# A change to a kernel

A Trainium2 kernel in raw Bass. Each change is traced through the code before it is run; then its result is given, and at the end why.

## The inputs

From the reference program:

~~~python
D_MODEL = 1024
BATCH = 1
SEQ = 512
DEPTH = 2
CTX_LEN = 256
GRID_W = 64
BLOCK = 128
WINDOW = 128
ROPE_BASE = 10000.0
EPS = 1e-6
NEG_INF = -1e30
H_A = 8
HKV_A = 2
G_A = H_A // HKV_A
HD_A = 64
SCALE_A = HD_A ** -0.5
H_B = 8
Q_LORA = 384
KV_LORA = 256
NOPE_B = 64
ROPE_B = 32
V_B = 64
SCALE_B = (NOPE_B + ROPE_B) ** -0.5
W_C = 512
CONV_K = 3
W_BRANCH = 512
IN_SIZES = (H_A * HD_A, HKV_A * HD_A, HKV_A * HD_A, W_BRANCH,
            Q_LORA, KV_LORA, ROPE_B, W_BRANCH,
            W_C, W_C, W_C, W_BRANCH,
            D_MODEL, D_MODEL, D_MODEL)
D_IN = sum(IN_SIZES)
HEAD_DIM = 64
Q_BLOCK = 128
NEG_BIG = -1e30
F_MIN = 1e-6
A_HEADS = 6
A_KV_HEADS = 2
ROPE_THETA = 10000.0
B_HEADS = 4
B_KEY_DIM = 64
B_CHUNK = 64
C_HEADS = 6
C_KV_HEADS = 2
C_BRANCHES = ((128, 1), (512, 4), (2048, 16))
D_FF = 2816
CONV_W = 3
A_W = A_HEADS * HEAD_DIM
B_W = B_HEADS * HEAD_DIM
B_K = B_HEADS * B_KEY_DIM
C_W = C_HEADS * HEAD_DIM
MIX_W = A_W + B_W + C_W
IN_W = sum(SPLITS)
def setup_inputs(seed=0):
    out = dict(first_inputs(seed))
    for name, value in second_inputs(seed + 1).items():
        if name != "x":
            out[name + "_2"] = value
    return out
def setup_inputs(seed=0):
    import zlib
    import numpy as np
    out = dict(_drawn_inputs(seed))
    spreads = {}
    factors = {'sink': 8.0,
     'g_qa': 8.0,
     'g_kva': 8.0,
     'b_ada_2': 2.681,
     'norm_g_2': 4.975,
     'a_q_norm_2': 8.0,
     'a_k_norm_2': 8.0,
     'b_out_norm_2': 8.0,
     'c_q_norm_2': 8.0,
     'c_k_norm_2': 8.0,
     'conv_b_2': 7.842}
    for name, (base, spread) in spreads.items():
        noise = np.random.default_rng([zlib.crc32(name.encode()), seed]).standard_normal(out[name].shape)
        drawn = base * np.exp(spread * noise) if base else spread * noise
        out[name] = jnp.asarray(drawn.astype(out[name].dtype))
    for name, factor in factors.items():
        out[name] = (out[name] * factor).astype(out[name].dtype)
    return out
~~~

## The kernel

This version passes the check below. Parts that the changes do not touch are left out, as marked.

~~~python
import numpy as np
import concourse.bass as bass
from concourse import mybir
from contextlib import ExitStack
F32 = mybir.dt.float32
F32R = mybir.dt.float32r
I32 = mybir.dt.int32
ALU = mybir.AluOpType
ACT = mybir.ActivationFunctionType
AX = mybir.AxisListType
P = 128
DM = 1024
KD = DM // P
SEQ = 512
CTX = 256
NT = SEQ + CTX
NXB = SEQ // P
NTB = NT // P
DEPTH = 2
# ... lines 20 to 22 left out
IN1 = dict(qa=0, ka=512, va=640, za=768, qlb=1280, kvlb=1664, krb=1920, zb=1952,
           bc=2464, cc=2976, uc=3488, zc=4000, g0=4512, g1=5536, g2=6560)
Z1 = ("za", "zb", "zc")
HEADS_A, HEADS_B = 8, 8
# ... lines 27 to 64 left out
    for name, key, source, start, n in rows:
# ... lines 66 to 80 left out
    ident = np.eye(P, dtype=np.float32)
    ones = np.ones((P, P), np.float32)
    blocks = np.kron(np.eye(2, dtype=np.float32), np.ones((64, 64), np.float32))
# ... lines 84 to 102 left out
    after = np.where(k <= q, 0.0, NEG).astype(np.float32)
# ... lines 104 to 137 left out
    def up(self, sem, key=None):
        n = self.count[sem.name] = self.count.get(sem.name, 0) + 1
        if key is not None:
            assert (sem.name, key) not in self.events, (sem.name, key)
            self.events[sem.name, key] = n
        return sem, 1
    def at(self, sem, key):
        if sem.name.startswith("evacuated"):
            return self.events["use", key]
        return self.known[sem.name, key] if self.known else 1
    def slot(self, key):
        return self.events["slot", key]
def program(nc, D, out, known, stop=None):
    led = Ledger(known)
    up, at = led.up, led.at
    ctx = ExitStack()
    with ctx:
        BASE = 16544
        ctx.enter_context(nc.sbuf_tensor("arena", [P, int(ARENA_KB * 256)], F32))
        def place(name, shape, kb, dt=F32):
            return nc.alloc_sbuf_tensor_at(name, shape, dt, offset=BASE + int(kb * 1024))
        XT = place("XT", [P, KD, NT], 0)
        R0 = 24
        HH = place("HH", [P, KD, NT], R0, F32R)
        HL = place("HL", [P, KD, NT], R0 + 24, F32R)
# ... lines 163 to 165 left out
        MA = R0 + 48
# ... lines 167 to 170 left out
        NRAW, NWS = 3, 2
# ... lines 172 to 175 left out
        CK = RAWK + 34
        VEC = place("VEC", [P, VCOLS], CK)
        CK += VCOLS * 4 / 1024
        CONST = place("CONST", [P, 7 * P], CK)
        CK += 7 * P * 4 / 1024
        ROPE = place("ROPE", [P, 4 * SEQ], CK)
        ROPEK = CK
        CK += 8
        ident, ones, blockones, rot_a, rot_32, mask_prev, mask_next = (CONST[:, i * P:(i + 1) * P] for i in range(7))
        cos_a, sin_a, cos_b, sin_b = (ROPE[:, i * SEQ:(i + 1) * SEQ] for i in range(4))
        SINK = place("SINK", [P, DEPTH * HEADS_A], CK); CK += .0625
# ... lines 187 to 195 left out
        SMALL = place("SMALL", [P, 64], CK); CK += .25
        epsb = place("epsb", [P, 8], CK); CK += .0625
# ... lines 198 to 225 left out
        KVNH = place("KVNH", [P, 2, NT], MA + 18, F32R)
        KVNL = place("KVNL", [P, 2, NT], MA + 24, F32R)
        KR = place("KR", [P, NT], MA + 30)
        QA = place("QA", [P, 4, NT], MA + 33)
        KA = place("KA", [P, NT], MA + 45)
        VA = place("VA", [P, NTB, P], MA + 48)
        QLRAW = place("QLRAW", [P, 5, NT], MA + 51)
# ... lines 233 to 239 stand in the diff
        PTA = [[place(f"PTA{i}{h}", [P, 640], MA + 66 + 5 * i + 2.5 * h) for h in range(2)] for i in range(2)]
        TAPE = place("TAPE", [P, 640], MA + 76)
        QS = place("QS", [P, HEADS_B, NT], MA + 48)
        KS = [place(f"KS{h}", [P, NT], MA + kb) for h, kb in enumerate((0, 3, 6, 9, 12, 15, 45))] + [KR]
        QRP = place("QRP", [P, 2, NT], MA + 72)
        T1 = place("T1", [P, SEQ], MA + 78)
        VB = place("VB", [P, NTB, 512], MA + 72)
        YUB = place("YUB", [P, 4, NT], MA + 48)
        PRS = [[place(f"PRS{i}{h}", [P, NT], RAWK + 12 + 4 * i + 8 * h) for h in range(2)] for i in range(NWS)]
        PT = [[place(f"PT{i}{h}", [P, NT], MA + 18 + 6 * i + 3 * h) for h in range(2)] for i in range(2)]
# ... lines 250 to 299 left out
        TB2 = place("TB2", [P, SEQ], R0 + 62)
# ... lines 301 to 310 stand in the diff
        split_value = sem("split_value")
# ... lines 312 to 318 left out
        x_in = [sem(f"x_in{tb}") for tb in range(NTB)]
# ... lines 320 to 345 left out
        def pair_probs(eng, a, l, n, h):
            key = (a, l, n, "s")
            if h == 1 and a == "a":
                eng.wait_ge(evacuated[led.slot(key)], at(evacuated[led.slot(key)], key))
            else:
                eng.wait_ge(probs_ready, at(probs_ready, (a, l, n, h)))
        probs_slot = {}
# ... lines 353 to 360 left out
        def ring_count():
            return sum(1 for u in units if u[2] and u[3] not in SPARE_TILES)
# ... lines 363 to 377 left out
        def latent_probs(l, n, h):
            return PRS[probs_slot[l]][h] if n % 2 else GV[h]
# ... lines 380 to 388 left out
        def vec(name, key, i=0):
            c = COLUMN[name, key] + i
            return VEC[:, c:c + 1]
        def segs(T):
            return [(0, SEQ)] if T == SEQ else [(0, SEQ), (SEQ, CTX)]
        def tokens(l):
            return NT if l == 0 else SEQ
# ... lines 396 to 404 left out
        def window_units(l):
            got = []
            for j in range(HEADS_A // 2):
                for qb in range(NTB if l == 0 else NXB):
                    own, after = [(SEQ, CTX)], []
                    if qb < NXB:
                        first = max(qb - 1, 0)
                        own = [(first * P, (qb - first + 1) * P), (SEQ, CTX)]
                        after = [((qb + 1) * P, P)] if qb < NXB - 1 else []
                    tape = 0 if 0 < qb < NXB else P
                    got.append((j, qb, own + after, tape))
            return got
        def window_keys(unit):
            return sum(n for _, n in unit[2])
# ... lines 419 to 476 left out
        def entry_units(norm):
            _, l, _, i = norm
# ... lines 479 to 505 left out
                    (QX, KX, 3, 0), (q[1], KX, 3, 1)]
# ... lines 507 to 513 stand in the diff
                    if group[0] % 4 == held[0]:
                        group[0] += 1
                    g = group[0] % 4
                    group[0] += 1
                led.events["slot", key] = g
                if uses[g]:
                    pe.wait_ge(evacuated[g], uses[g])
                if other_half[g]:
                    sem, read = other_half[g]
                    pe.wait_ge(sem, at(sem, read))
# ... lines 524 to 530 stand in the diff
                led.events["use", key] = uses[g]
            def reserve(key, loads, spare=None, after=None):
                slot = ring_count() % NWS if spare is None else spare
# ... lines 534 to 536 left out
            def take(key, loads, spare=None, after=None):
                tiles, n_split = reserve(key, loads, spare, after)
                pe.wait_ge(w_low, n_split)
                return tiles
            def given_back(key):
                led.events["unit_used", key] = led.count[product_ready.name]
            def channels(ps, unit, kt, c0, width, H, L, T, k0=0, first=True, last=True, stride=P, new=None,
                         midway=None, tokens0=0):
                wh, wl = unit
                spans = segs(T) if tokens0 == 0 else [(0, T)]
                for k in range(kt):
                    if midway is not None and k == kt // 2:
                        midway()
                    if new is not None:
                        pe.wait_ge(low_done(new(k0 + k)), at(low_done(new(k0 + k)), new(k0 + k)))
# ... lines 552 to 559 left out
            def token_major(ps, unit, kt, width, H, L, tb, off=0, stride=P):
                wh, wl = unit
                for k in range(kt):
                    w = [x[:, k * stride:k * stride + width] for x in (wh, wl)]
                    for i, (a, b) in enumerate(((H, w[0]), (H, w[1]), (L, w[0]))):
                        ins = nc.tensor.matmul(ps[:, off:off + width], a[:, k, tb * P:(tb + 1) * P], b,
                                               start=k == 0 and i == 0, stop=k == kt - 1 and i == 2)
                return ins
            def w_in1(key, l, col):
                return take(key, [("w_in", l * DM, KD, col, P, P)])
            def gemm1(l, name, j, col, T, new=None, pieces=None, piece=64, midway=None):
                unit = w_in1((l, name, j), l, col) if pieces is None else \
                    take((l, name, j), [("w_in", l * DM, KD, c, piece, P, piece * i) for i, c in enumerate(pieces)])
                ps = open_group((l, name, j))
                channels(ps, unit, KD, 0, P, HH, HL, T, new=new, midway=midway).then_inc(
                    *up(product_ready, (l, name, j)))
                given_back((l, name, j))
# ... lines 577 to 842 left out
            def got(key):
                g = led.slot(key)
                pe.wait_ge(evacuated[g], at(evacuated[g], key))
# ... lines 846 to 906 left out
            def z_load(l, b, j):
                cols = [IN1["za"] + j * 64, IN1["za"] + (j + 4) * 64] if b == 0 else \
                    [IN1["zb"] + j * P, IN1["zb"] + j * P + 64]
                return [("w_in", l * DM, KD, c, 64, P, 64 * i) for i, c in enumerate(cols)]
# ... lines 911 to 939 left out
            def first_layer(l):
# ... lines 941 to 946 left out
                for j in range(4):
                    midway = None
                    if l and j == 0:
                        midway = lambda: block_sums((0, "postc"), dve_step, (6, 7), (4, 5))
                    if l and j == 3:
                        midway = lambda: block_spread((l, "prec"), (4, 5))
# ... lines 953 to 965 left out
                rotate_a(l, 1)
                gemm1(l, "krb", 0, None, NT, pieces=[IN1["krb"]] * 4, piece=32)
                latent_sum(l, "kvlb", 2, NT)
                rotate_a(l, 2)
# ... lines 970 to 986 stand in the diff
                    for name in ("cc", "uc", "bc"):
                        gemm1(l, name, j, IN1[name] + j * P, T)
                    gemm1(l, "zc", j, IN1["zc"] + j * P, T)
# ... lines 990 to 994 left out
            def outputs_by_part():
# ... lines 996 to 1001 left out
                for m in range(KD):
                    midway = None
                    if m == 0:
                        midway = lambda: block_sums((0, "post"), dve_step, (7,), (0, 1, 2, 3))
                    if m == 5:
                        held[0] = None
                        midway = lambda: block_sums((1, "pre"), pool_step, (7,), (0, 1, 2, 3))
                    ps = open_group((0, "oc", m))
                    channels(ps, held_units[m], KD, 0, P, MH, ML, CTX, midway=midway, tokens0=SEQ).then_inc(
# ... lines 1011 to 1024 left out
            def qr_load(l, t):
                order = sorted(range(4 * t, 4 * t + 4), key=rope_group)
                return [("w_qb", l * 384, 3, head * 96 + 64, 32, P, 32 * i) for i, head in enumerate(order)]
            def latent_projections(l, T, first):
# ... lines 1029 to 1039 left out
                for t in range(2):
                    unit = take((l, "wq", t), [("w_qb", l * 384, 3, (4 * t + i) * 96, 64, 256, 64 * i) for i in range(4)])
                    for j in (2 * t, 2 * t + 1):
                        ps = open_group((l, "q", j))
                        channels(ps, unit, 3, P * (j % 2), P, QNH, QNL, T, stride=256).then_inc(
# ... lines 1045 to 1047 left out
                    given_back((l, "wq", t))
                unit = take((l, "wk"), [("w_kvb", l * 256, 2, head * P, 64, 512, 64 * head) for head in range(HEADS_B)])
                for j in range(4):
                    ps = open_group((l, "k", j))
# ... lines 1052 to 1067 stand in the diff
                        got((l, "q", j))
                        got((l, "k", j))
                        if j % 2 == 0:
                            pe.wait_ge(to_pe, at(to_pe, (l, "qr", j // 2)))
                            pe.wait_ge(pool_out, at(pool_out, (l, "empty", j // 2)))
                        if j == 0:
                            pe.wait_ge(to_pe, at(to_pe, (l, "kr", "kept")))
                    qs = slice(qb * P, (qb + 1) * P)
                    for h in range(2):
                        half, c = open_group(("B", l, n, "s", h), h), 0
                        for start, m in keys:
                            ins = nc.tensor.matmul(half[:, c:c + m], QS[:, 2 * j + h, qs], KS[2 * j + h][:, start:start + m],
                                                   start=True, stop=True)
                            c += m
                        ins.then_inc(*up(product_ready, ("B", l, n, "s", h)))
# ... lines 1083 to 1096 stand in the diff
                    o = [i for i, x in enumerate(parts) if x[0] == j and x[1] <= qb * P < x[1] + x[2]][0]
                    if o >= 2 and qb * P == parts[o][1]:
                        pe.wait_ge(act_out, at(act_out, ("B", l, "sums", o - 2)))
                    c = 512 * (o % 2) + qb * P - parts[o][1]
                    blocks = window_blocks(us[n])
                    for i, b in enumerate(blocks):
                        for h in range(2):
                            ins = nc.tensor.matmul(sums[64 * h:64 * h + 64, c:c + P],
                                                   VB[:, b, (2 * j + h) * 64:(2 * j + h + 1) * 64],
# ... lines 1106 to 1116 stand in the diff
                    if n >= 2:
# ... lines 1118 to 1126 stand in the diff
                    c = 0
                    for i, (start, m) in enumerate(keys):
                        for h in range(2):
                            hs = slice(64 * h, 64 * h + 64)
                            ins = nc.tensor.matmul(halves[h][:, c:c + m], QA[hs, j, qb * P:(qb + 1) * P],
                                                   KA[hs, start:start + m], start=True, stop=True)
                            if i == len(keys) - 1:
                                ins.then_inc(*up(product_ready, ("A", l, n, "s", h)))
# ... lines 1135 to 1148 stand in the diff
                    if o >= 2 and qb * P == parts[o][1]:
                        pe.wait_ge(act_out, at(act_out, ("A", l, "sums", o - 2)))
                    c = 512 * (o % 2) + qb * P - parts[o][1]
                    blocks = window_blocks(us[n])
                    for i, b in enumerate(blocks):
                        for h in range(2):
                            hs = slice(64 * h, 64 * h + 64)
                            ins = nc.tensor.matmul(sums[hs, c:c + P], VA[:, b, hs],
# ... lines 1157 to 1173 stand in the diff
                        transposes(n - 1, 0)
                    if n >= 2:
# ... lines 1176 to 1181 stand in the diff
                inverse = (RINV, RINVB)[b]
                for qb in range(T // P):
# ... lines 1184 to 1188 left out
            def rotate_a(l, j):
                got((l, "qa", j))
                ps = open_group((l, "qa_rot", j))
                raw = QA[:, j, 0:SEQ] if j < 4 else KA[:, 0:SEQ]
                nc.tensor.matmul(ps[:, 0:SEQ], rot_a, raw, start=True, stop=True).then_inc(
                    *up(product_ready, (l, "qa_rot", j)))
# ... lines 1195 to 1198 left out
            def w_in2(l, name, j):
                a = name[0]
                if name in ("aq", "cq") and j < 3:
                    pieces = [IN2[name] + j * 64, IN2[name] + (j + 3) * 64]
# ... lines 1203 to 1208 left out
            def open_beside(key, unit, sem, read):
                g = led.slot(unit)
                led.events["slot", key] = g
                other_half[g] = (sem, read)
# ... lines 1213 to 1297 left out
                def scores(n):
                    j, qb = PAIRS[n]
                    ps = open_group((a, l, n, "s"), n % 2)
                    for h in range(2):
                        hs = slice(64 * h, 64 * h + 64)
                        nc.tensor.matmul(ps[:, 512 * h:512 * h + 512], QN2[a][hs, j, qb * P:(qb + 1) * P], QN2[a][hs, 3, :],
                                         start=True, stop=True).then_inc(*up(product_ready, (a, l, n, "s", h)))
# ... lines 1305 to 1579 left out
        for n, (key, loads, split, _, _) in enumerate(units):
# ... lines 1581 to 1583 left out
            def ahead(key, by=1):
                upto = min(w_index(key) + by, len(split_units) - 1)
                while done[0] <= upto:
                    emit(done[0])
                    done[0] += 1
            return ahead
        @block.scalar
        def _(act):
# ... lines 1592 to 1602 left out
            def ready(key):
                act.wait_ge(product_ready, at(product_ready, key))
                return psum[led.slot(key)]
            def freed(key):
                return up(evacuated[led.slot(key)], key)
# ... lines 1608 to 1632 left out
            def root_blocks(key, blocks):
                ps = ready(key)
                b0, b1 = blocks[0], blocks[-1] + 1
                A(RCOL[:, b0:b1], ps[:, b0:b1], ACT.Sqrt, bias=epsb[:, 0:1], scale=1.0 / DM).then_inc(*freed(key))
            def load_root():
                A(SMALL[:, 7:8], epsb[:, 0:1], ACT.Sqrt)
            def root(key, T, n, rstd):
                ps = ready(key)
                A(rstd[:, 0:T], ps[:, 0:T], ACT.Sqrt, bias=epsb[:, 0:1], scale=1.0 / n).then_inc(*freed(key))
            for tb in range(NTB):
                ps = ready(("xT", tb))
                A(XT[:, :, tb * P:(tb + 1) * P], ps[:, :].rearrange("p (k t) -> p k t", t=P), ACT.Copy).then_inc(
# ... lines 1645 to 1652 left out
            act.wait_ge(dve_step, at(dve_step, "lb_max"))
            A(LB[:, 8:16], LB[:, 0:8], ACT.Exp).then_inc(*up(act_out, "lb_exp"))
# ... lines 1655 to 1668 stand in the diff
                            key = ("B", l, n, "s", h)
                            act.wait_ge(to_act, at(to_act, ("B", l, n, h)))
                            if n >= 2:
                                act.wait_ge(product_ready, at(product_ready, ("B", l, n - 2, "t", h)))
# ... lines 1673 to 1675 left out
                    for o, (j, t0, tn, last) in enumerate(parts):
                        if last == n - 3:
                            act.wait_ge(product_ready, at(product_ready, ("B", l, last, "o")))
                            A(YUB[:, j, t0:t0 + tn], psum[3][:, 512 * (o % 2):512 * (o % 2) + tn], ACT.Copy).then_inc(
                                *(freed(("B", l, "sums")) if o == len(parts) - 1 else up(act_out, ("B", l, "sums", o))))
            def window_attention(l):
                us, parts = window_units(l), window_sums(l)
                N = len(us)
# ... lines 1684 to 1694 stand in the diff
                            key = ("A", l, n, "s", h)
                            act.wait_ge(evacuated[led.slot(key)], at(evacuated[led.slot(key)], key))
                            if n >= 2:
                                act.wait_ge(product_ready, at(product_ready, ("A", l, n - 2, "t", h)))
# ... lines 1699 to 1704 stand in the diff
                            A(YUA[:, j, t0:t0 + tn], psum[3][:, 512 * (o % 2):512 * (o % 2) + tn], ACT.Copy).then_inc(
                                *(freed(("A", l, "sums")) if o == len(parts) - 1 else up(act_out, ("A", l, "sums", o))))
                act.wait_ge(to_act, at(to_act, ("A", l, "sinks")))
                A(SMALL[:, 16:16 + 2 * N], SMALL[:, 16:16 + 2 * N], ACT.Exp).then_inc(*up(act_out, ("A", l, "sinks")))
# ... lines 1709 to 1722 left out
            def gates(l, b, T):
                for m0 in range(0, KD, 2):
                    ahead((l, "wb", b, m0))
                    for m in (m0, m0 + 1):
# ... lines 1727 to 1729 left out
                        if m >= 2:
                            old = (l, "br", b, m - 2)
                            act.wait_ge(evacuated[led.slot(old)], at(evacuated[led.slot(old)], old))
# ... lines 1733 to 1737 left out
            def first_layer(l):
# ... lines 1739 to 1751 left out
                for j in range(4):
# ... lines 1753 to 1763 left out
                    A(QA[:, j, 0:T], ps[:, 0:T], ACT.Copy, scale=0.125).then_inc(*freed(key))
# ... lines 1765 to 1774 left out
                for j in range(2):
# ... lines 1776 to 1778 left out
                    A(QLRAW[:, 3 + j, :], ps[:, 0:NT], ACT.Copy).then_inc(*freed(key))
                    if j == 0:
                        root((l, "qlb"), T, 384, RSTD)
                    act.wait_ge(evacuated[led.slot(key)], at(evacuated[led.slot(key)], key))
# ... lines 1783 to 1785 left out
                key = (l, "krb", 0)
                ahead(key)
# ... lines 1788 to 1806 stand in the diff
                    ahead((l, "wqr", t))
                    ps = ready(key)
                    A(QRP[:, t, 0:T], ps[:, 0:T], ACT.Copy, scale=SCALE_B).then_inc(*freed(key))
# ... lines 1810 to 1819 left out
                for j in range(4):
                    key = (l, "k", j)
                    ps = ready(key)
                    if j == 3:
                        act.wait_ge(to_pe, at(to_pe, (l, "kr", "kept")))
                    for head in (2 * j, 2 * j + 1):
                        rows = nope_rows(head)
                        ins = A(KS[head][rows, :], ps[rows, 0:NT], ACT.Copy)
# ... lines 1828 to 1837 stand in the diff
                for j in range(4):
                    key = (l, "cc", j)
                    ahead(key)
                    ps = ready(key)
                    if j:
                        act.wait_ge(evacuated[led.slot((l, "uc", j - 1))],
                                    at(evacuated[led.slot((l, "uc", j - 1))], (l, "uc", j - 1)))
                    A(CU[:, 0:T], ps[:, 0:T], ACT.Copy).then_inc(*freed(key))
# ... lines 1846 to 1852 left out
                for m in range(KD):
# ... lines 1854 to 1859 left out
                    A(OUT[:, m, 0:SEQ], ps[:, 0:SEQ], ACT.Copy).then_inc(*freed(key))
                outputs_by_part()
            def outputs_by_halves():
# ... lines 1863 to 1870 left out
                def first_half(m):
                    ps = ready((1, "o", m, 0))
                    square_part(post, m, ps[:, 0:HALF], 0, HALF, dve_step)
                    A(OUTP[0][:, m, half(1)], ps[:, 0:HALF], ACT.Copy).then_inc(*freed((1, "o", m, 0)))
# ... lines 1875 to 2356 left out
        def _(dve):
            V = nc.vector
            def ready(key):
                dve.wait_ge(product_ready, at(product_ready, key))
                return psum[led.slot(key)]
            def freed(key):
                return up(evacuated[led.slot(key)], key)
            def own(key):
                dve.wait_ge(evacuated[led.slot(key)], at(evacuated[led.slot(key)], key))
# ... lines 2366 to 2487 left out
            def modulation_biases(rows):
                for chunk in completed(rows):
                    name, l, c = chunk
                    per = CHUNK // P
                    sums = SMALL[:, 64 - per:64]
# ... lines 2493 to 2501 left out
            def first_modulation():
# ... lines 2503 to 2509 left out
                got = ps[:, 0:2 * n].rearrange("p (j v) -> p j v", v=2)
# ... lines 2511 to 2514 left out
            def rotate(key, x, cos, sin, temp, done):
                ps = ready(key)
                step(V.tensor_tensor(temp[:, :], ps[:, 0:SEQ], sin, ALU.mult))
                V.tensor_tensor(x, x, cos, ALU.mult).then_inc(*freed(key))
                own(key)
                V.tensor_tensor(x, x, temp[:, :], ALU.add).then_inc(*up(to_pe, done))
                dve.wait_ge(to_pe, led.count[to_pe.name])
# ... lines 2522 to 2524 left out
            def rotate_q(l, t, T):
# ... lines 2526 to 2528 left out
                V.tensor_tensor(x, x, cos_b, ALU.mult).then_inc(*freed(key))
# ... lines 2530 to 2537 left out
            def rotate_a(l, j):
                own((l, "qa", j))
                x = QA[:, j, 0:SEQ] if j < 4 else KA[:, 0:SEQ]
                rotate((l, "qa_rot", j), x, cos_a, sin_a, T1a, (l, "qa", j))
# ... lines 2542 to 2553 left out
            def latent_attention(l):
                us = latent_units(l)
                N = len(us)
                for n in range(N + 1):
                    if n < N:
                        keys = window_keys(us[n])
                        for h in range(2):
                            ps = ready(("B", l, n, "s", h))
                            V.tensor_reduce(NMAX[:, 2 * n + h:2 * n + h + 1], ps[:, 0:keys], AX.X, ALU.max,
# ... lines 2563 to 2585 stand in the diff
                        keys = window_keys(us[n])
                        for h in range(2):
# ... lines 2588 to 2591 left out
                            low = l * HEADS_A + j + 4 * h
# ... lines 2593 to 2605 stand in the diff
                extra = SMALL[:, 16:16 + 2 * N]
                V.tensor_tensor(extra.rearrange("p (j q h) -> p j q h", q=nq, h=2),
                                NMAX[:, 0:2 * N].rearrange("p (j q h) -> p j q h", q=nq, h=2),
                                sink.rearrange("p (h j o) -> p j o h", h=2, o=1).to_broadcast([P, 4, nq, 2]),
# ... lines 2610 to 2616 left out
            def gates(l, b, T):
                sg, tm = merged(b)[3:5]
                for m in range(KD):
# ... lines 2620 to 2628 left out
                    first = b == 1
# ... lines 2630 to 2643 left out
            def first_layer(l):
# ... lines 2645 to 2668 left out
                for j in range(3):
                    own((l, "qlb", j))
                    gv = value((l, "qn", j))
                    ins = V.scalar_tensor_tensor(gv[:, 0:T], QLRAW[:, j, 0:T], vec("g_qa", l, j), RSTD[:, 0:T],
                                                 ALU.mult, ALU.mult)
# ... lines 2674 to 2679 stand in the diff
                    own((l, "kvlb", j))
                    gv = value((l, "kvn", j))
                    ins = V.scalar_tensor_tensor(gv[:, :], QLRAW[:, 3 + j, :], vec("g_kva", l, j), RSTDK[:, :],
                                                 ALU.mult, ALU.mult)
# ... lines 2684 to 2691 stand in the diff
                for t in range(2):
# ... lines 2693 to 2697 left out
                ins.then_inc(*up(to_pe, (l, "kr", "kept")))
# ... lines 2699 to 3131 left out
    _, counts = build({})
    nc, _ = build(counts)
    r = run(nc, [arrays], core_ids=[0])
    return np.asarray(r.results[0]["out"]).reshape(1, SEQ, DM)
~~~

## The check

Each version is built for the chip and then run in the instruction-level simulator with its race detector on. The run must end, and the outputs must be finite and agree with the reference within bounds. A version can fail by a data race, a semaphore race, a deadlock, NaN or inf, wrong values, a read of memory that it has not written, or a refusal by the build. The simulator fills memory that was never written with NaN and refuses most reads of bytes that still belong to an earlier tile. The race detector takes semaphore waits and drains, with what follows from them, as order. Queue order serves between TensorE's matmuls and transposes, except in the row-tile case below; on another engine it does not order a compute instruction's write after an earlier compute instruction's read, whatever the distance. It also counts as data races, when nothing orders them, two engines on one PSUM bank and 32-partition quadrant, reads included; two matmuls from different row tiles of one tiling mode into one bank and quadrant; and two Pool instructions in which different Q7 cores both read or both write the same 16 partitions, the cores being counted from each operand's start partition. A wait on an engine's compute instruction covers its earlier compute instructions. Most reads of SBUF or PSUM bytes last written under another tensor's name are refused, padding included.

## Change 1, to the kernel above

~~~diff
--- before.py
+++ after.py
@@ -233,7 +233,7 @@
         SQM = [place(f"SQM{i}", [P, NT], MA + 66 + 3 * i) for i in range(3)]
         RSTDK = place("RSTDK", [P, NT], MA + 72)
         VCH = place("VCH", [P, NT], MA + 61)
-        T1a = place("T1a", [P, SEQ], MA + 78)
+        T1a = place("T1a", [P, SEQ], MA + 79)
         YUA = place("YUA", [P, 4, NT], MA + 33)
         SA = [place(f"SA{h}", [P, 640], MA + 51 + 2.5 * h) for h in range(2)]
         PA = [[place(f"PA{i}{h}", [P, 640], MA + 56 + 5 * i + 2.5 * h) for h in range(2)] for i in range(2)]
@@ -301,10 +301,15 @@
         OSQ = QP
         SZ2 = [place(f"SZ2{i}", [P, SEQ], R0 + 56 + 2 * i) for i in range(2)]
         psum = [ctx.enter_context(nc.psum_tensor(f"ps{g}", [P, 1024], F32)) for g in range(4)]
+        def turned_pieces(h, blocks):
+            pieces = [(0, (2, 4)[h], psum[2][:, 512 * h:512 * h + 512], 0, min(blocks, 4))]
+            if blocks > 4:
+                pieces.append((1, (4, 2)[h], psum[2][:, 512 * (1 - h):512 * (1 - h) + 512], 4, blocks - 4))
+            return pieces
         def sem(name):
             return ctx.enter_context(nc.semaphore(name))
         product_ready = sem("product_ready")
-        evacuated = [sem(f"evacuated{g}") for g in range(4)]
+        evacuated = [sem(f"evacuated{g}") for g in range(5)]
         loaded = [sem(f"loaded{i}") for i in range(NRAW)]
         w_high = sem("w_high")
         w_low = sem("w_low")
@@ -507,7 +512,7 @@
         @block.tensor
         def _(pe):
             group, held = [0], [None]
-            uses, other_half = [0] * 4, [None] * 4
+            uses, other_half = [0] * 5, [None] * 5
             raw_n, gemm_n = [0], [0]
             def open_group(key, g=None):
                 if g is None:
@@ -524,7 +529,7 @@
                     other_half[g] = None
                 uses[g] += 1
                 led.events["use", key] = uses[g]
-                return psum[g]
+                return psum[g] if g < 4 else None
             def share_group(key, g):
                 led.events["slot", key] = g
                 uses[g] += 1
@@ -970,17 +975,15 @@
                 gemm1(l, "qa", 4, IN1["ka"], NT)
                 rotate_a(l, 3)
                 got((l, "krb", 0))
-                ps = open_group((l, "kr_rot"))
+                ps = open_group((l, "kr_rot"), 3)
                 nc.tensor.matmul(ps[:, 0:SEQ], rot_32, KR[:, 0:SEQ], start=True, stop=True).then_inc(
                     *up(product_ready, (l, "kr_rot")))
-                gemm1(l, "vch", 0, IN1["va"], NT, midway=lambda: rotate_a(l, 4))
-                first = take((l, "wqr", 0), qr_load(l, 0))
-                window_attention(l)
+                unit = w_in1((l, "vch", 0), l, IN1["va"])
+                first = window_attention(l, unit)
                 if l:
                     modulation_columns(ATTENTION_ROWS[0:len(ATTENTION_ROWS) // 2])
                 latent_projections(l, T, first)
-                first = take((l, "zb", 0), z_load(l, 1, 0))
-                latent_attention(l)
+                first = latent_attention(l)
                 merge(l, 1, T, first)
                 merge(l, 0, T)
                 for j in range(4):
@@ -1052,16 +1055,14 @@
                     channels(ps, unit, 2, P * j, P, KVNH, KVNL, NT, stride=512,
                              new=None if j else lambda k: (l, "kvn", k)).then_inc(*up(product_ready, (l, "k", j)))
                 given_back((l, "wk"))
-                unit = take((l, "wv"), [("w_kvb_v", l * 256, 2, 0, 512, 512)])
-                for tb in range(NTB):
-                    ps = open_group((l, "vb", tb))
-                    token_major(ps, unit, 2, 512, KVNH, KVNL, tb, stride=512).then_inc(
-                        *up(product_ready, (l, "vb", tb)))
-                given_back((l, "wv"))
             def latent_attention(l):
                 us, parts = latent_units(l), window_sums(l)
                 N = len(us)
-                probs_slot[l] = ring_count() % NWS
+                def value_blocks(unit, blocks):
+                    for tb in blocks:
+                        ps = open_group((l, "vb", tb), 2 + tb % 2)
+                        token_major(ps, unit, 2, 512, KVNH, KVNL, tb, stride=512).then_inc(
+                            *up(product_ready, (l, "vb", tb)))
                 def scores(n):
                     j, qb, keys = us[n]
                     if n and us[n - 1][0] != j or n == 0:
@@ -1083,14 +1084,17 @@
                 def transposes(n, h):
                     key = ("B", l, n, "s", h)
                     pe.wait_ge(evacuated[led.slot(key)], at(evacuated[led.slot(key)], key))
-                    ps = open_group(("B", l, n, "t", h), 2)
-                    for b in range(window_keys(us[n]) // P):
-                        ins = nc.tensor.transpose(ps[:, b * P:(b + 1) * P], latent_probs(l, n, h)[:, b * P:(b + 1) * P], ident)
+                    for piece, g, ps, b0, blocks in turned_pieces(h, window_keys(us[n]) // P):
+                        open_group(("B", l, n, "t", h, piece), g)
+                        for b in range(blocks):
+                            ins = nc.tensor.transpose(ps[:, b * P:(b + 1) * P],
+                                                      latent_probs(l, n, h)[:, (b0 + b) * P:(b0 + b + 1) * P], ident)
                     ins.then_inc(*up(product_ready, ("B", l, n, "t", h)))
                 def values(n):
                     j, qb, keys = us[n]
                     for h in range(2):
-                        got(("B", l, n, "t", h))
+                        for piece in turned_pieces(h, window_keys(us[n]) // P):
+                            got(("B", l, n, "t", h, piece[0]))
                     if n == 0:
                         for tb in range(NTB):
                             got((l, "vb", tb))
@@ -1106,11 +1110,19 @@
                                                    PT[n % 2][h][:, i * P:(i + 1) * P],
                                                    start=i == 0, stop=i == len(blocks) - 1)
                     ins.then_inc(*up(product_ready, ("B", l, n, "o")))
+                unit = take((l, "wv"), [("w_kvb_v", l * 256, 2, 0, 512, 512)])
+                value_blocks(unit, range(0, 3))
                 pe.wait_ge(to_pe, at(to_pe, (l, "kr")))
+                scores(0)
+                value_blocks(unit, range(3, NTB))
+                given_back((l, "wv"))
+                first = take((l, "zb", 0), z_load(l, 1, 0))
+                probs_slot[l] = ring_count() % NWS
                 sums = open_group(("B", l, "sums"), 3)
                 for n in range(N + 2):
                     if n < N:
-                        scores(n)
+                        if n:
+                            scores(n)
                         modulation_units(attention_rows(l, n))
                     if 1 <= n <= N:
                         transposes(n - 1, 0)
@@ -1118,9 +1130,18 @@
                         values(n - 2)
                     if 1 <= n <= N:
                         transposes(n - 1, 1)
-            def window_attention(l):
+                return first
+            def window_attention(l, unit):
                 us, parts = window_units(l), window_sums(l)
                 N = len(us)
+                def value_channels(ps, k0, k1):
+                    for k in range(k0, k1):
+                        w = [x[:, k * P:(k + 1) * P] for x in unit]
+                        for i, (a, b) in enumerate(((w[0], HH), (w[0], HL), (w[1], HH))):
+                            for t0, tn in segs(NT):
+                                ins = nc.tensor.matmul(ps[:, t0:t0 + tn], a, b[:, k, t0:t0 + tn],
+                                                       start=k == 0 and i == 0, stop=k == KD - 1 and i == 2)
+                    return ins
                 def scores(n):
                     j, qb, keys, _ = us[n]
                     halves = [open_group(("A", l, n, "s", h), h) for h in range(2)]
@@ -1135,14 +1156,17 @@
                         c += m
                 def transposes(n, h):
                     pe.wait_ge(probs_ready, at(probs_ready, ("A", l, n, h)))
-                    ps = open_group(("A", l, n, "t", h), 2)
-                    for b in range(window_keys(us[n]) // P):
-                        ins = nc.tensor.transpose(ps[:, b * P:(b + 1) * P], PA[n % 2][h][:, b * P:(b + 1) * P], ident)
+                    for piece, g, ps, b0, blocks in turned_pieces(h, window_keys(us[n]) // P):
+                        open_group(("A", l, n, "t", h, piece), g)
+                        for b in range(blocks):
+                            ins = nc.tensor.transpose(ps[:, b * P:(b + 1) * P],
+                                                      PA[n % 2][h][:, (b0 + b) * P:(b0 + b + 1) * P], ident)
                     ins.then_inc(*up(product_ready, ("A", l, n, "t", h)))
                 def values(n):
                     j, qb, keys, _ = us[n]
                     for h in range(2):
-                        got(("A", l, n, "t", h))
+                        for piece in turned_pieces(h, window_keys(us[n]) // P):
+                            got(("A", l, n, "t", h, piece[0]))
                     if n == 0:
                         got((l, "va"))
                     o = [i for i, x in enumerate(parts) if x[0] == j and x[1] <= qb * P < x[1] + x[2]][0]
@@ -1157,17 +1181,27 @@
                                                    PTA[n % 2][h][:, i * P:(i + 1) * P],
                                                    start=i == 0, stop=i == len(blocks) - 1)
                     ins.then_inc(*up(product_ready, ("A", l, n, "o")))
+                values_of = open_group((l, "vch", 0), 2)
+                value_channels(values_of, 0, 2)
+                rotate_a(l, 4)
+                value_channels(values_of, 2, 5)
                 pe.wait_ge(to_pe, at(to_pe, (l, "qa", 4)))
-                sums = open_group(("A", l, "sums"), 3)
+                scores(0)
+                value_channels(values_of, 5, KD).then_inc(*up(product_ready, (l, "vch", 0)))
+                given_back((l, "vch", 0))
+                first = take((l, "wqr", 0), qr_load(l, 0))
+                sums = psum[3]
                 for n in range(N + 2):
-                    if n < N:
+                    if 0 < n < N:
                         scores(n)
-                    if n == 0:
+                    if n == 1:
                         got((l, "vch", 0))
-                        ps = open_group((l, "va"), 2)
+                        ps = open_group((l, "va"), 3)
                         for tb in range(NTB):
                             ins = nc.tensor.transpose(ps[:, tb * P:(tb + 1) * P], VCH[:, tb * P:(tb + 1) * P], ident)
                         ins.then_inc(*up(product_ready, (l, "va")))
+                    if n == 2:
+                        open_group(("A", l, "sums"), 3)
                     if n < N:
                         modulation_units(attention_rows(l, n, True))
                     if 1 <= n <= N:
@@ -1176,6 +1210,7 @@
                         values(n - 2)
                     if 1 <= n <= N:
                         transposes(n - 1, 1)
+                return first
             def spread_sums(l, b, j, T):
                 pe.wait_ge(to_pe, at(to_pe, ("AB"[b], l, "inv")))
                 ps = open_group((l, "yN", b, j))
@@ -1655,14 +1690,23 @@
             def latent_attention(l):
                 us, parts = latent_units(l), window_sums(l)
                 N = len(us)
+                def value_blocks(blocks):
+                    for tb in blocks:
+                        key = (l, "vb", tb)
+                        ps = ready(key)
+                        A(VB[:, tb, :], ps[:, 0:512], ACT.Copy).then_inc(*freed(key))
+                value_blocks(range(0, 3))
                 for n in range(N + 3):
+                    if n == 1:
+                        value_blocks(range(3, NTB))
                     if 1 <= n <= N:
                         key = ("B", l, n - 1, "t", 0)
-                        keys = window_keys(us[n - 1])
-                        ps = ready(key)
+                        act.wait_ge(product_ready, at(product_ready, key))
                         if n >= 3:
                             act.wait_ge(product_ready, at(product_ready, ("B", l, n - 3, "o")))
-                        A(PT[(n - 1) % 2][0][:, 0:keys], ps[:, 0:keys], ACT.Copy).then_inc(*freed(key))
+                        for piece, _, ps, b0, blocks in turned_pieces(0, window_keys(us[n - 1]) // P)[::-1]:
+                            A(PT[(n - 1) % 2][0][:, b0 * P:(b0 + blocks) * P], ps[:, 0:blocks * P], ACT.Copy).then_inc(
+                                *freed(key + (piece,)))
                     if n < N:
                         keys = window_keys(us[n])
                         for h in range(2):
@@ -1684,11 +1728,12 @@
                 for n in range(N + 3):
                     if 1 <= n <= N:
                         key = ("A", l, n - 1, "t", 0)
-                        keys = window_keys(us[n - 1])
-                        ps = ready(key)
+                        act.wait_ge(product_ready, at(product_ready, key))
                         if n >= 3:
                             act.wait_ge(product_ready, at(product_ready, ("A", l, n - 3, "o")))
-                        A(PTA[(n - 1) % 2][0][:, 0:keys], ps[:, 0:keys], ACT.Copy).then_inc(*freed(key))
+                        for piece, _, ps, b0, blocks in turned_pieces(0, window_keys(us[n - 1]) // P)[::-1]:
+                            A(PTA[(n - 1) % 2][0][:, b0 * P:(b0 + blocks) * P], ps[:, 0:blocks * P], ACT.Copy).then_inc(
+                                *freed(key + (piece,)))
                     if n < N:
                         keys = window_keys(us[n])
                         for h in range(2):
@@ -1699,6 +1744,13 @@
                             c = 2 * n + h
                             A(PA[n % 2][h][:, 0:keys], SA[h][:, 0:keys], ACT.Exp, bias=NMAX[:, c:c + 1], scale=-1.0,
                               accum_out=RSUM[:, c:c + 1]).then_inc(*up(probs_ready, ("A", l, n, h)))
+                    if n == 0:
+                        key = (l, "vch", 0)
+                        ps = ready(key)
+                        A(VCH[:, :], ps[:, 0:NT], ACT.Copy).then_inc(*freed(key))
+                        key = (l, "va")
+                        ps = ready(key)
+                        A(VA[:, :, :].rearrange("p b v -> p (b v)"), ps[:, 0:NT], ACT.Copy).then_inc(*freed(key))
                     for o, (j, t0, tn, last) in enumerate(parts):
                         if last == n - 3:
                             act.wait_ge(product_ready, at(product_ready, ("A", l, last, "o")))
@@ -1788,19 +1840,14 @@
                 ps = ready(key)
                 A(KR[:, :], ps[:, 0:NT], ACT.Copy).then_inc(*freed(key))
                 root((l, "kvlb"), NT, 256, RSTDK)
+                A(SMALL[:, 7:8], epsb[:, 0:1], ACT.Exp)
                 key = (l, "qa", 4)
                 ahead(key)
                 for j in range(2):
                     high((l, "kvn", j), KVNH[:, j, :], NT)
                 ps = ready(key)
                 A(KA[:, :], ps[:, 0:NT], ACT.Copy).then_inc(*freed(key))
-                key = (l, "vch", 0)
-                ahead(key)
-                ps = ready(key)
-                A(VCH[:, :], ps[:, 0:NT], ACT.Copy).then_inc(*freed(key))
-                key = (l, "va")
-                ps = ready(key)
-                A(VA[:, :, :].rearrange("p b v -> p (b v)"), ps[:, 0:NT], ACT.Copy).then_inc(*freed(key))
+                ahead((l, "vch", 0))
                 window_attention(l)
                 for t in range(2):
                     key = (l, "qr", t)
@@ -1828,10 +1875,6 @@
                     ins.then_inc(*freed(key))
                 ahead((l, "wv"))
                 act.wait_ge(to_pe, at(to_pe, (l, "qr", 1)))
-                for tb in range(NTB):
-                    key = (l, "vb", tb)
-                    ps = ready(key)
-                    A(VB[:, tb, :], ps[:, 0:512], ACT.Copy).then_inc(*freed(key))
                 latent_attention(l)
                 merge(l, 1, T)
                 merge(l, 0, T)
@@ -2563,23 +2606,26 @@
                                             negate=True).then_inc(*up(to_act, ("B", l, n, h)))
                     if n >= 1:
                         key = ("B", l, n - 1, "t", 1)
-                        keys = window_keys(us[n - 1])
-                        ps = ready(key)
+                        dve.wait_ge(product_ready, at(product_ready, key))
                         if n >= 3:
                             dve.wait_ge(product_ready, at(product_ready, ("B", l, n - 3, "o")))
-                        V.tensor_copy(PT[(n - 1) % 2][1][:, 0:keys], ps[:, 0:keys]).then_inc(*freed(key))
+                        for piece, _, ps, b0, blocks in turned_pieces(1, window_keys(us[n - 1]) // P)[::-1]:
+                            V.tensor_copy(PT[(n - 1) % 2][1][:, b0 * P:(b0 + blocks) * P], ps[:, 0:blocks * P]).then_inc(
+                                *freed(key + (piece,)))
                     if n < N:
                         modulation_rows(attention_rows(l, n))
                 own(("B", l, N - 1, "s", 1))
                 V.reciprocal(RINVB[:, 0:2 * N], RSUM[:, 0:2 * N]).then_inc(*up(to_pe, ("B", l, "inv")))
-            def window_attention(l):
-                us = window_units(l)
-                N, nq = len(us), tokens(l) // P
+            def window_masks(l):
                 sink = SINK[:, l * HEADS_A:(l + 1) * HEADS_A]
                 step(V.tensor_scalar(NSINK[:, l * HEADS_A:(l + 1) * HEADS_A], sink, -1.0, None, ALU.mult))
                 step(V.memset(TAPE[:, P:512], 0.0))
                 step(V.tensor_copy(TAPE[:, 0:P], mask_prev))
                 step(V.tensor_copy(TAPE[:, 512:640], mask_next))
+            def window_attention(l):
+                us = window_units(l)
+                N, nq = len(us), tokens(l) // P
+                sink = SINK[:, l * HEADS_A:(l + 1) * HEADS_A]
                 for n in range(N + 1):
                     if n < N:
                         j, qb, _, tape = us[n]
@@ -2593,13 +2639,17 @@
                             V.tensor_tensor_reduce(SA[h][:, 0:keys], ps[:, 0:keys], TAPE[:, tape:tape + keys], -1.0,
                                                    NSINK[:, low:low + 1], ALU.add, ALU.min,
                                                    NMAX[:, 2 * n + h:2 * n + h + 1]).then_inc(*freed(key))
+                        if n == 0:
+                            own((l, "krb", 0))
+                            rotate((l, "kr_rot"), KR[:, 0:SEQ], cos_b, sin_b, T1a, (l, "kr"))
                     if n >= 1:
                         key = ("A", l, n - 1, "t", 1)
-                        keys = window_keys(us[n - 1])
-                        ps = ready(key)
+                        dve.wait_ge(product_ready, at(product_ready, key))
                         if n >= 3:
                             dve.wait_ge(product_ready, at(product_ready, ("A", l, n - 3, "o")))
-                        V.tensor_copy(PTA[(n - 1) % 2][1][:, 0:keys], ps[:, 0:keys]).then_inc(*freed(key))
+                        for piece, _, ps, b0, blocks in turned_pieces(1, window_keys(us[n - 1]) // P)[::-1]:
+                            V.tensor_copy(PTA[(n - 1) % 2][1][:, b0 * P:(b0 + blocks) * P], ps[:, 0:blocks * P]).then_inc(
+                                *freed(key + (piece,)))
                     if n < N:
                         modulation_rows(attention_rows(l, n, True))
                 own(("A", l, N - 1, "s", 1))
@@ -2674,6 +2724,7 @@
                     ins.then_inc(*valued((l, "qn", j)))
                 dve.wait_ge(split_value, led.count[split_value.name])
                 rotate_a(l, 1)
+                window_masks(l)
                 inverse_root((l, "kvlb"), RSTDK, NT)
                 rotate_a(l, 2)
                 for j in range(2):
@@ -2684,8 +2735,6 @@
                     ins.then_inc(*valued((l, "kvn", j)))
                 dve.wait_ge(split_value, led.count[split_value.name])
                 rotate_a(l, 3)
-                own((l, "krb", 0))
-                rotate((l, "kr_rot"), KR[:, 0:SEQ], cos_b, sin_b, T1a, (l, "kr"))
                 rotate_a(l, 4)
                 window_attention(l)
                 latent_keys(l, HEADS_B - 2)
~~~

### Trace

1. Hunks in order.
 - T1a moves from MA+78 to MA+79.
 - `turned_pieces` cuts psum[2] into two bank groups, 2 and 4; `evacuated`, `uses` and `other_half` grow to 5; `open_group` returns None for g=4.
 - PE first_layer: kr_rot takes slot 3, and vch moves into `window_attention`. The wqr and zb takes move into the attentions.
 - PE latent: vb in slots 2 and 3, three blocks before `scores(0)` and three after; transposes in pieces.
 - PE window: vch in slot 2, split around `rotate_a(l, 4)` and `scores(0)`; va in slot 3 at n==1; sums opened at n==2.
 - ACT: vb copies around n=0, VCH and VA copies at n==0, pieces copied in reverse, an Exp preload.
 - DVE: `window_masks` early, kr rotation at n==0, pieces in reverse.

2. Does T1a meet TAPE? TAPE is 640*4 = 2560 bytes, MA+76 to 78.5. T1a was 78 to 80, and `window_masks` now runs before rotations 2, 3 and 4. At 79 to 81 it is clear. SQM and RSTDK end at 75, QLRAW at 66. VB spans 72 to 84, so 81 lies in already placed space. VB's writer keeps `act.wait_ge(to_pe, at(to_pe, (l, "qr", 1)))`, a later DVE event than T1a's last read. Closed.

3. Pieces. A unit of 5 blocks: h=0 writes group 2 (bank 0 of psum[2], 4 blocks) and group 4 (bank 1, 1 block); h=1 writes group 4 (bank 1, 4 blocks) and group 2 (bank 0, 1 block). With 6 blocks the split is 4+2; with 2 or 4 only piece 0 exists. Each bank always has the same group number, and each open waits `evacuated[g]` at `uses[g]`. For h=1, piece 0 waits for ACT's copy of h=0 piece 1, then piece 1 waits for ACT's piece 0. ACT and DVE both increment these semaphores, but only one use is outstanding, so the counts cannot be confused. The reverse order of copies frees piece 1 first, matching h=1's first open.

4. Can a whole-psum[2] use meet group 4? vch fills 768 columns, both banks, under slot 2 only. The first transposes, h=0 of unit 0, open group 2 first and so wait for VCH's copy; got vch stands before them too. After the loop, n=N+1 runs `values(N-1)`, whose `got` covers every piece of both halves, so later slot-2 users find bank 1 read. Unit 0 has four blocks (128+256+128), so h=1 first uses group 4, after that wait. Closed in both attentions.

5. VCH's bytes: MA+61 to 64, overlapping PA[1][0] (61 to 63.5) and PA[1][1] (63.5 to 66), and QLRAW rows 3 and 4. ACT writes VCH after PA[0], which waited for DVE's unit-0 evacuation, later than DVE's kvn reads of QLRAW. PE transposes VCH at n==1; ACT waits `ready((l, "va"))` before leaving n=0, so PA[1] is written after those reads. VA is needed at `values(0)`, n==2, behind `got((l, "va"))`.

6. Slot 3 in the window: kr_rot, va, sums. DVE frees kr_rot at n==0 after the scores. PE opens va at n==1 and waits for that; ACT frees va; sums opens at n==2 and waits. Is there a ring? ACT n=0 needs va. PE n=1 needs `scores(1)`, hence DVE's n=0 evacuations, and VCH's copy, which ACT does before asking for va. DVE n=0 needs only `scores(0)`, kr_rot and modulation rows for n=0, whose PE call precedes n=1. No ring.

7. `rotate_a(l, 4)` opens an automatic slot while vch holds 2 and kr_rot holds 3. Slot 2 would wait for vch, still unfinished on the same queue; slot 3 would wait for a DVE step behind `scores(0)`. The slot is `group[0] % 4` with earlier opens partly left out, so it must be 0 or 1 and the printed lines cannot settle it. With two automatic opens removed, the count here is five past krb's if kvlb's sum takes one. This remains the open risk.

8. vch accumulation: first matmul k=0, i=0 starts each of the spans (0,512) and (512,256), one per bank; the stop is at k=7, i=2. `rotate_a` and `scores(0)` write other slots when step 7 is 0 or 1. As the Trainium skill's PSUM page states, a start clears only its own bank and quadrants, so the partial sums survive.

9. Latent vb: slots 2,3,2 then 3,2,3. PE vb2 waits for ACT's vb0 copy. Then `scores(0)`, vb3 to vb5; vb5 waits for vb3's copy, which ACT makes at n==1 after exp of unit 0. That exp needs DVE's unit-0 maxima, ahead of DVE's modulation rows. PE then opens sums on slot 3 behind vb5's copy. No ring.

10. Overlaps there: PT (MA+18 to 30) lies on KVNH and KVNL. ACT writes PT[0][0] after ready vb5; DVE writes PT[0][1] after product_ready of unit 0's t,1, issued later on PE. The Trainium skill's TensorE page has matmuls completing in program order, so both waits cover vb's reads. PRS for odd n lies in a ring tile: ACT's first write is at n=1, after vb5, wv's last reader. `probs_slot` is still taken after the zb take, so it names the same slot.

11. KR: PE waits `(l, "kr")` before latent scores; DVE's `latent_keys(l, HEADS_B - 2)` follows `window_attention`. `rotate` waits on its own evacuation and ends with a to_pe wait, so T1a and KR are ordered. Pool's lines are left out; the `(l, "kr")` event still exists by name.

12. Weights: order vch, wqr, ..., wv, zb is unchanged. ACT's `ahead((l, "vch", 0))` does its part of splitting wqr before the window and `ahead((l, "wv"))` its part of splitting zb, so for PE's moved takes ACT's part comes earlier on ACT. `given_back` follows the last use in both. The Exp preload reads epsb and writes the spare SMALL column, finite.

13. Weighing. No printed line shows a fault. The riskiest new access is VCH over PA[1], closed by `ready((l, "va"))` in trip 0. The remaining doubt is the automatic slot of rotation 4, which would deadlock if 2 or 3. The forecast is a pass.

Verdict before the run: it passes the check (chance of passing: 76 in 100).

### Result

The version passed the check.

## Why change 1 passed

A near version deadlocked:

~~~text
DeadlockException: Deadlock detected!
simulate(): machine quiescent with 21 timeline(s) still parked — deadlock:
  core 0 I-1080: parked on SemWait { wait: SyncWait { sync_type: semaphore, id: 101, ant_name: Some("evacuated0"), wait_mode: sem_ge_imm, wait_value: Some(9), wait_reg: None }, receive_overhead_ns: 12 }
  core 0 I-18737: parked on SemWait { wait: SyncWait { sync_type: semaphore, id: 110, ant_name: Some("w_low"), wait_mode: sem_ge_imm, wait_value: Some(14), wait_reg: None }, receive_overhead_ns: 0 }
[cut]
~~~

From that version to this one:

~~~diff
--- before.py
+++ after.py
@@ -976,5 +976,5 @@
                 rotate_a(l, 3)
                 got((l, "krb", 0))
-                ps = open_group((l, "kr_rot"))
+                ps = open_group((l, "kr_rot"), 3)
                 nc.tensor.matmul(ps[:, 0:SEQ], rot_32, KR[:, 0:SEQ], start=True, stop=True).then_inc(
                     *up(product_ready, (l, "kr_rot")))
~~~

The riskiest place is the PSUM slot of `kr_rot`. Its rotation on DVE moved from before `rotate_a(l, 4)` to `if n == 0:` in the window attention, after DVE has taken both maxima of unit 0. So until `scores(0)` has run, nothing frees the slot that `kr_rot` holds.

`scores(0)` always opens slots 0 and 1 (`open_group(("A", l, n, "s", h), h)`), and `pe.wait_ge(evacuated[g], uses[g])` waits for the last user. With `kr_rot` in slot 0 or 1, PE waits for DVE's release while DVE waits for the products of `scores(0)`: a ring. `open_group((l, "kr_rot"), 3)` keeps `kr_rot` off both. The next opening of slot 3, for `va` at `n == 1`, comes after that release could happen.

The near version differs only in the missing `3`. Its message has I-1080 parked on `evacuated0` at 9, likely PE at `scores(0)` with `kr_rot` as slot 0's ninth use. The `w_low` wait of I-18737 is likely downstream.

The pin also keeps `kr_rot` from advancing `group[0]`. `rotate_a(l, 4)` therefore takes the number that `kr_rot` took in the near version, likely 0, and DVE frees it before the window attention. The wait rule comes from the code; the parked semaphore comes from the message.

On a chip. No chip run of this version is shown, and a pass in the simulator leaves that open.

The trace in hindsight. The forecast was right. Steps 6 and 7 decided it. Step 6 follows slot 3 through `kr_rot`, `va` and the sums and finds no ring, but does not say that slot 0 or 1 would have closed one with `scores(0)`.

Step 7 rested on left-out lines: the automatic slot of `rotate_a(l, 4)`, "so it must be 0 or 1". The pass settles that it is neither 2 nor 3 in either layer. The near version's `evacuated0` makes 0 likely in the layer that hung. Step 7's count, five past krb's, agrees with 0 if krb's slot was 3. Step 11 left Pool's lines unseen; the pass leaves no race on KR that the detector reports.

To carry over. When the release of a PSUM slot is moved behind a later product, check that no matmul needed for that product opens the same slot, and count automatically assigned slots as well as pinned ones.
